# A change to a kernel

A Trainium2 kernel in raw Bass. Each change is traced through the code before it is run; then its result is given, and at the end why.

## The inputs

From the reference program:

~~~python
D_MODEL = 1024
BATCH = 1
SEQ = 1024
DEPTH = 2
CHUNK = 64
SSD_HEADS = 16
SSD_HEAD_DIM = 64
SSD_INNER = SSD_HEADS * SSD_HEAD_DIM
SSD_GROUPS = 2
SSD_STATE = 128
SSD_CONV = 4
SSD_CHUNK = CHUNK
SSD_CONV_DIM = SSD_INNER + 2 * SSD_GROUPS * SSD_STATE
SGU_BLOCK = 128
SGU_GROUPS = 8
SGU_WIDTH = 1024
SGU_GROUP_DIM = SGU_WIDTH // SGU_GROUPS
EVEN_IN = SSD_INNER + SSD_CONV_DIM + SSD_HEADS + 2 * SGU_WIDTH
EVEN_MIX = SSD_INNER + SGU_WIDTH
DIFF_HEADS = 8
DIFF_HEAD_DIM = 64
DIFF_V_DIM = 2 * DIFF_HEAD_DIM
DIFF_QK = DIFF_HEADS * 2 * DIFF_HEAD_DIM
Q_BLOCK = 128
D_FF = 4 * D_MODEL
DEEPNORM_ALPHA = (2 * DEPTH) ** 0.25
DEEPNORM_BETA = (8 * DEPTH) ** -0.25
N_EVEN = (DEPTH + 1) // 2
N_ODD = DEPTH // 2
LN_EPS = 1e-5
kernel_name = 'hybrid_ssd_sgu_diffattn_deepnorm'
~~~

The reference program's inputs, by name, type and shape:

~~~text
x: float32 [1, 1024, 1024]
even_w_in: float32 [1, 1024, 4624]
even_conv_w: float32 [1, 4, 1536]
even_conv_b: float32 [1, 1536]
even_dt_bias: float32 [1, 16]
even_a_log: float32 [1, 16]
even_d: float32 [1, 16]
even_ssd_norm_w: float32 [1, 1024]
even_sgu_ln_g: float32 [1, 1024]
even_sgu_ln_b: float32 [1, 1024]
even_sgu_w: float32 [1, 8, 128, 128]
even_sgu_b: float32 [1, 8, 128]
even_w_out: float32 [1, 2048, 1024]
odd_w_qkv: float32 [1, 1024, 3072]
odd_lambda_q1: float32 [1, 64]
odd_lambda_k1: float32 [1, 64]
odd_lambda_q2: float32 [1, 64]
odd_lambda_k2: float32 [1, 64]
odd_subln_w: float32 [1, 128]
odd_w_out: float32 [1, 1024, 1024]
ln_mix_g: float32 [2, 1024]
ln_mix_b: float32 [2, 1024]
ln_ffn_g: float32 [2, 1024]
ln_ffn_b: float32 [2, 1024]
mlp_w_up: float32 [2, 1024, 4096]
mlp_w_down: float32 [2, 4096, 1024]
~~~

## The kernel

This version passes the check below. Parts that the changes do not touch are left out, as marked.

~~~python
import math
from contextlib import ExitStack, contextmanager
import concourse.bass as bass
from concourse import mybir
F32 = mybir.dt.float32
F32R = mybir.dt.float32r
ALU = mybir.AluOpType
ACT = mybir.ActivationFunctionType
P = 128
D = 1024
SEQ = 1024
KT = D // P
TT = SEQ // P
HALF = 512
F_FF = 4 * D
HEADS = 16
HPT = 2
GROUPS = 2
TPG = KT // GROUPS
CONV = 4
CHUNK = 64
QK = D
SGU_G = 8
DIFF_H = 8
ALPHA = 4.0 ** 0.25
EPS = 1e-5
LAMBDA_INIT = 0.8 - 0.6 * math.exp(-0.3)
SCALE = 64 ** -0.5
NEG = -1e30
SHARED = 46400 // 4 + TT * D
COL_Z, COL_X = 0, D
COL_B = 2 * D
COL_C = COL_B + GROUPS * P
COL_DT = COL_C + GROUPS * P
COL_U = COL_DT + HEADS
COL_V = COL_U + D
N_DT, N_SSD = 0, 1
SSD_TILES = 2 + 2 * TPG
N_SGU = N_SSD + GROUPS * SSD_TILES
N_MLP0 = N_SGU + SGU_G
N_ATT = N_MLP0 + F_FF // P
N_MLP1 = N_ATT + 3 * DIFF_H
N_END = N_MLP1 + F_FF // P
Q_SSD = 0
Q_V = Q_SSD + KT
Q_SGU = Q_V + KT
Q_MLP0 = Q_SGU + SGU_G
Q_ATT = Q_MLP0 + F_FF // P
Q_MLP1 = Q_ATT + DIFF_H
Q_END = Q_MLP1 + F_FF // P
D_SSD = 0
D_SGU = D_SSD + KT // 2
D_MLP0 = D_SGU + SGU_G // 2
D_MLP1 = D_MLP0 + F_FF // P // 2
D_END = D_MLP1 + F_FF // P // 2
H_SGU = KT
H_MLP0 = H_SGU + SGU_G
H_MLP1 = H_MLP0 + F_FF // P
ROW_CW, ROW_CB, ROW_NW, ROW_SUB = 0, CONV * 12, CONV * 12 + 12, CONV * 12 + 20
ROWS = ROW_SUB + 1
SMALL = 11
DA, ACS, DT, DECAY, CHUNKDECAY = range(5)
ORDER = [7, 0, 6, 1, 5, 2, 4, 3]
BLOCKS = TT + 1
GROUP = ((0, 1, 6, 7), (2, 3, 4, 5))
UP_AT = {0: (0, 0), 1: (0, 1), 2: (1, 0), 3: (1, 1), 5: (2, 0), 7: (2, 1)}
SPLIT_AT = {1: 1, 3: 2, 5: 3}
UNITS = [(s, b) for gr in GROUP for s in gr for b in range(2)]
UNITS_AT = {0: (0, 0), 1: (0, 3), 2: (3, 6), 3: (6, 8), 4: (8, 10), 5: (10, 12), 6: (12, 14), 7: (14, 16)}
class Chain:
    def __init__(self, eng, sem):
        self.eng, self.sem, self.k, self.off = eng, sem, 0, 0
    def __call__(self, ins):
        ins.then_inc(self.sem, 1)
        self.k += 1
        self.eng.wait_ge(self.sem, self.off + self.k)
    @contextmanager
    def loop(self, times, steps):
        with self.eng.Fori(0, times) as i:
            off, k = self.off, self.k
            if steps:
                self.off = self.off + i * steps
            yield i
            assert self.k - k == steps, (self.k - k, steps)
            self.off, self.k = off, k + steps * times
class Index:
    def __init__(self, at, off=0, half=0):
        self.at, self.off, self.half = at, off, half
    def __add__(self, k):
        return Index(self.at + k, self.off, self.half)
    def count(self, k, per=1):
        return self.off * per + (self.at * per + k)
    @property
    def slot(self):
        return self.at % 2
    def filled(self):
        return self.half * 16 + 16 * (self.at // 2 + 1)
def build(nc, t, out):
    with ExitStack() as ctx:
        program(nc, ctx, t, out)
def program(nc, ctx, t, out):
    def sb(name, shape, dt=F32, at=None):
        return (at or ctx).enter_context(nc.sbuf_tensor(name, shape, dt))
    def sem(name):
        return ctx.enter_context(nc.semaphore(name))
    act_hi = sb("act_hi", [P, KT, SEQ], F32R)
    act_lo = sb("act_lo", [P, KT, SEQ], F32R)
    at = ExitStack()
    ysq_sum = sb("ysq_sum", [P, GROUPS, SEQ], at=at)
    ysq_new = sb("ysq_new", [P, SEQ], at=at)
    at.close()
    hid_hi = sb("hid_hi", [P, 2, SEQ], F32R)
    hid_lo = sb("hid_lo", [P, 2, SEQ], F32R)
    wu_raw = sb("wu_raw", [P, 2, KT, P])
    wu_hi = sb("wu_hi", [P, 2, KT, P], F32R)
# ... lines 116 to 130 left out
    ostat = sb("ostat", [P, 3, TT])
    def share(*tensors, at=None):
        at = at or ctx
        return [sb(name, shape, dt, at) for name, shape, dt in tensors]
    at = ExitStack()
    big, = share(("big", [P, TT, D], F32), at=at)
    ssd_at = ExitStack()
    upper, negmask, par, parj, parf = share(
        ("upper", [P, P], F32),
        ("negmask", [P, P], F32),
        ("par", [P, TT, 5, HEADS], F32), ("parj", [P, TT, 5, HPT], F32), ("parf", [P, 8], F32), at=ssd_at)
    tmp_at = ExitStack()
    rows, d_rows, d_rep, dtT, dtb, sp, a_row, lrow = share(
        ("rows", [ROWS, P], F32), ("d_rows", [KT, 2], F32), ("d_rep", [KT, P], F32), ("dtT", [HEADS, SEQ], F32),
        ("dtb", [HEADS, 1], F32), ("sp", [P, 6, P], F32), ("a_row", [P, HEADS], F32), ("lrow", [P, 4, 64], F32),
        at=tmp_at)
    tmp_at.close()
    cT, b_tok, cb, cin, xsT, x_dt, x_dec, c_dec, mt, state = share(
        ("cT", [P, SEQ], F32), ("b_tok", [P, TT, P], F32), ("cb", [P, SEQ], F32), ("cin", [P, CONV - 1 + SEQ], F32),
        ("xsT", [P, SEQ], F32), ("x_dt", [P, TT, P], F32), ("x_dec", [P, TT, P], F32), ("c_dec", [P, SEQ], F32),
        ("mt", [P, SEQ], F32), ("state", [P, TT, P], F32), at=tmp_at)
    tmp_at.close()
    ssd_at.close()
    vgam, vbet = share(("vgam", [P, D], F32), ("vbet", [P, D], F32), at=tmp_at)
    tmp_at.close()
    u_t, v_g, ws, wsT, bs = share(("u_t", [P, SEQ], F32), ("v_g", [P, TT, P], F32), ("ws", [P, P], F32),
                                  ("wsT", [P, P], F32), ("bs", [P, P], F32), at=tmp_at)
    tmp_at.close()
    at.close()
    relu_h, sq_h, gam, bet = share(("relu_h", [P, 2, HALF], F32), ("sq_h", [P, 2, HALF], F32),
                                   ("gam", [P, D], F32), ("bet", [P, D], F32), at=at)
    at.close()
    q_hi, q_lo, k_hi, k_lo, v_hi, v_lo, pt_hi, pt_lo = share(
        *[(f"{x}_{y}", [P, SEQ], F32R) for x in "qk" for y in ("hi", "lo")],
        *[(f"{x}_{y}", [P, TT, P], F32R) for x in ("v", "pt") for y in ("hi", "lo")], at=at)
    tab, e01 = share(("tab", [P, SEQ], F32), ("e01", [P, 2, BLOCKS * P], F32), at=at)
    at.close()
    sb("shared", [P, SHARED - TT * D])
    acc = sb("acc", [P, TT, D])
    qs = ((q_hi, q_lo), (hid_hi[:, 1, :], hid_lo[:, 1, :]))
    ks = ((k_hi, k_lo), (wd_hi[:, 1, :], wd_lo[:, 1, :]))
    vT = wd_raw[:, 1, :]
    osq = wd_raw[:, 1, 0:HALF]
    up_ps = [ctx.enter_context(nc.psum_tensor(f"up_ps{i}", [P, SEQ], F32)) for i in range(2)]
    dn_ps = [ctx.enter_context(nc.psum_tensor(f"dn_ps{i}", [P, SEQ], F32)) for i in range(2)]
# ... lines 176 to 198 left out
    ln_std = sem("ln_std")
    ln_done = sem("ln_done")
    dve_step = sem("dve_step")
    act_step = sem("act_step")
# ... lines 203 to 242 left out
    vg_ready = sem("vg_ready")
# ... lines 244 to 278 left out
    def halves(x):
        return x.rearrange("p (b n) -> p b n", b=2)
    def eight(ps):
        return ps[:, :].rearrange("p (k n) -> p k n", k=KT)
    def mlp_load(eng, load, l, n0):
        with eng.Fori(0, F_FF // P // 2) as i:
            for u in range(2):
                load(Index(n0 + u, i * 2, i), t["mlp_w_up"][l], (i * 2 + u) * P)
    def mlp_strips(eng, strip, l, q0):
        with eng.Fori(0, F_FF // P // 2) as i:
            for u in range(2):
                strip(Index(q0 + u, i * 2, i), t["mlp_w_down"][l], i * 2 * P + u * P)
    def ln_load(eng, number, gname, bname, l):
        eng.wait_ge(ln_done, TT * number)
        eng.dma_start(gam[:, :], t[gname][l].partition_broadcast(P)).then_inc(ln_in, 16)
        eng.dma_start(bet[:, :], t[bname][l].partition_broadcast(P)).then_inc(ln_in, 16)
    def ln_order(number):
        return [s for gr in GROUP for s in gr] if number == 3 else list(range(TT))
    def wait_piece(eng, p):
        if p % 4 == 3:
            eng.wait_ge(v_done, TT * (p // 4 + 1))
        else:
            eng.wait_ge(v_piece, p // 4 * 3 + p % 4 + 1)
    def ebuf(s):
        w = (s + 1) * P
        return slice(0, w) if s >= 4 else slice(BLOCKS * P - w, BLOCKS * P)
    def four(ps):
        return ps.rearrange("p (k n) -> p k n", k=4)
    def hid_group(hid, gr):
        pairs = hid[:, 0, :].rearrange("p (a n) -> p a n", n=2 * P)
        return pairs[:, 0:4:3, :] if gr == 0 else pairs[:, 1:3, :]
    def group_ps(ps, gr):
        return ps.rearrange("p (a n) -> p a n", n=2 * P)
    block = ctx.enter_context(nc.Block())
    @block.sync
    def _(sp_):
        def load(n, w, col):
            if n.at >= 2:
                sp_.wait_ge(wu_split, n.count(-1))
            sp_.dma_start(wu_raw[:, n.slot], w.rearrange("(k p) n -> p k n", p=P)[:, :, bass.ds(col, P)]
                          ).then_inc(wu_in[n.slot], 16)
        for i in range(4):
            sp_.dma_start(big[:, 2 * i:2 * i + 2, :], x_tok[:, 2 * i:2 * i + 2, :]).then_inc(x_in[i], 16)
        load(Index(N_DT), w_in, COL_DT)
        for g in range(GROUPS):
# ... lines 324 to 338 left out
        for s in range(TT):
            sp_.wait_ge(ln_done, TT * 4 + s + 1)
            sp_.dma_start(out_tok[:, s, :], acc[:, s, :]).then_inc(out_sent, 16)
        sp_.wait_ge(out_sent, 16 * TT)
    @block.gpsimd
    def _(pool):
        def strip(q, w, row):
            if q.at >= 2:
                pool.wait_ge(wd_split, q.count(-1))
            pool.dma_start(wd_raw[:, q.slot], w[bass.ds(row, P), :]).then_inc(wd_in[q.slot], 16)
        small = [
            (rows[ROW_CW:ROW_CB], t["even_conv_w"][0].rearrange("k (t p) -> (k t) p", p=P)),
# ... lines 351 to 359 left out
        for dst, src in small:
            pool.dma_start(dst, src).then_inc(small_in, 16)
        nc.gpsimd.memset(ident[:, :], 0.0).then_inc(consts, 1)
        nc.gpsimd.memset(upper[:, :], 1.0).then_inc(consts, 1)
        nc.gpsimd.memset(negmask[:, :], 0.0).then_inc(consts, 1)
        nc.gpsimd.memset(ones[:, :], 1.0).then_inc(consts, 1)
        pool.wait_ge(consts, 4)
        nc.gpsimd.affine_select(out=ident[:, :], in_=ident[:, :], compare_op=ALU.not_equal, fill=1.0, base=0,
                                pattern=[[-1, P]], channel_multiplier=1).then_inc(consts, 1)
        for m, fill in ((upper, 0.0), (negmask, NEG)):
            nc.gpsimd.affine_select(out=m[:, :], in_=m[:, :], compare_op=ALU.is_ge, fill=fill, base=0,
                                    pattern=[[1, P]], channel_multiplier=-1).then_inc(consts, 1)
        for j in range(2):
            strip(Index(Q_SSD + j), w_out0, j * P)
        sq_step = Chain(pool, pool_step)
        sq_step(nc.gpsimd.memset(ysq_sum[:, :, :], 0.0))
        for g in range(GROUPS):
            with sq_step.loop(TPG, 2) as j:
                pool.wait_ge(yg_ready, Index(g * TPG, j).count(1))
                y = big[:, bass.ds(j + g * TPG, 1), :].squeeze(1)
                sq_step(nc.gpsimd.tensor_tensor(ysq_new[:, :], y, y, ALU.mult))
                sq_step(nc.gpsimd.tensor_tensor(ysq_sum[:, g, :], ysq_sum[:, g, :], ysq_new[:, :], ALU.add))
        pool.wait_ge(rms_ready, 1)
        pool.dma_start(acc[:, :, :], x_tok).then_inc(acc_in, 16)
        pool.dma_start(vgam[:, :], t["even_sgu_ln_g"][0].partition_broadcast(P)).then_inc(ln_in, 16)
        pool.dma_start(vbet[:, :], t["even_sgu_ln_b"][0].partition_broadcast(P)).then_inc(ln_in, 16)
        for j in range(2, KT):
            strip(Index(Q_SSD + j), w_out0, j * P)
        for b in range(2):
            for kp in range(KT // 2):
                q = Q_V + b * (KT // 2) + kp
                pool.wait_ge(wd_split, q - 1)
                pool.dma_start(halves(wd_raw[:, q % 2]),
                               w_in[2 * kp * P:2 * (kp + 1) * P, COL_V + b * HALF:COL_V + (b + 1) * HALF]
                               .rearrange("(k p) n -> p k n", p=P)).then_inc(wd_in[q % 2], 16)
        pool.wait_ge(ln_done, TT)
        with pool.Fori(0, SGU_G // 2) as i:
            for u in range(2):
                g = i * 2 + u
                pool.dma_start(ws[:, :], t["even_sgu_w"][0].rearrange("g t s -> (g t) s")[bass.ds(g * P, P), :]
                               ).then_inc(g_in, 16)
                pool.dma_start(bs[0:1, :], t["even_sgu_b"][0][bass.ds(g, 1), :]).then_inc(g_in, 16)
                nc.gpsimd.tensor_copy(v_g[:, :, :], big[:, :, bass.ds(g * P, P)]).then_inc(vg_ready, 1)
                strip(Index(Q_SGU + u, i * 2, i), w_out0, i * 2 * P + (D + u * P))
                pool.wait_ge(mix_done, g + 1)
        ln_load(pool, 1, "ln_mix_g", "ln_mix_b", 0)
        mlp_strips(pool, strip, 0, Q_MLP0)
        nc.gpsimd.iota(tab[:, :], pattern=[[-1, SEQ]], base=SEQ - P, channel_multiplier=1,
                       allow_small_or_imprecise_dtypes=True).then_inc(tab_iota, 1)
        ln_load(pool, 2, "ln_ffn_g", "ln_ffn_b", 0)
        def att_strip(q, row):
            pool.wait_ge(wd_split, q.count(0))
            pool.dma_start(wd_raw[:, 0], w_out1[bass.ds(row, P), :]).then_inc(wd_in[q.slot], 16)
        with pool.Fori(0, DIFF_H // 2) as i:
            for u in range(2):
                att_strip(Index(Q_ATT + u, i * 2, i), i * 2 * P + u * P)
        pool.wait_ge(du_done, 2 * TT * DIFF_H)
        pool.wait_ge(wd_split, Q_MLP1)
        ln_load(pool, 3, "ln_mix_g", "ln_mix_b", 1)
        mlp_strips(pool, strip, 1, Q_MLP1)
        ln_load(pool, 4, "ln_ffn_g", "ln_ffn_b", 1)
    @block.tensor
    def _(pe):
        mm = nc.tensor.matmul
        def three(ps, hi, lo, mhi, mlo, start, stop):
            mm(ps, hi, mhi, start=start, stop=False)
            mm(ps, hi, mlo, start=False, stop=False)
            return mm(ps, lo, mhi, start=False, stop=stop)
        def up(n):
            pe.wait_ge(wu_split, n.count(1))
            for b in range(2):
                if n.at >= 2:
                    pe.wait_ge(up_free, n.count(b - 3, 2))
                for k in range(KT):
                    cut = slice(b * HALF, (b + 1) * HALF)
                    last = three(up_ps[n.slot][:, cut], wu_hi[:, n.slot, k, :], wu_lo[:, n.slot, k, :],
                                 act_hi[:, k, cut], act_lo[:, k, cut], k == 0, k == KT - 1)
                last.then_inc(up_done, 1)
        def down(d, width, q, h):
            pe.wait_ge(wd_split, q.count(width))
            for s in range(TT):
                if 8 * d.at + s >= 2:
                    pe.wait_ge(dn_free, d.count(s - 1, TT))
                for c in range(width):
                    if s == 0:
                        pe.wait_ge(hid_ready, h.count(c + 1))
                    w, row, tok = (q + c).slot, (c if width == 2 else q.slot), slice(s * P, (s + 1) * P)
                    for st, mv in ((hid_hi, wd_hi), (hid_hi, wd_lo), (hid_lo, wd_hi)):
                        for b in range(2):
                            cut = slice(b * HALF, (b + 1) * HALF)
                            last = mm(dn_ps[s % 2][:, cut], st[:, row, tok], mv[:, w, cut],
                                      start=(c == 0 and (st, mv) == (hid_hi, wd_hi)),
                                      stop=(c == width - 1 and st is hid_lo))
                last.then_inc(dn_done, 1)
        def transposes(src, number):
            for x, s in enumerate(ln_order(number)):
# ... lines 456 to 459 left out
                else:
                    pe.wait_ge(ln_done, TT * number + x + 1)
                for k in range(KT):
                    last = nc.tensor.transpose(up_ps[x % 2][:, k * P:(k + 1) * P], src[:, s, k * P:(k + 1) * P],
# ... lines 464 to 484 left out
        def feature_tile(g, j, more):
            J = Index(g * TPG, j)
            xn = Index(N_SSD + g * SSD_TILES + 2, j * 2, j)
            def running_sums(head, ps):
                for c in range(TT):
                    last = mm(ps[:, c * P:(c + 1) * P], parj[:, c, DA, head:head + 1].broadcast_to([P, P]),
                              upper[:, :], start=True, stop=True, skip_group_check=True)
                last.then_inc(cum_done, 1)
# ... lines 493 to 525 left out
        for g in range(GROUPS):
            n = N_SSD + g * SSD_TILES
            if g:
                pe.wait_ge(y_read, 5 * g)
            up(Index(n + 1))
            pe.wait_ge(silu_done, 6 * g + 1)
            if g == 0:
# ... lines 533 to 539 left out
            last.then_inc(bt_done, 1)
            up(Index(n + 2))
            turns = TPG - g
            with pe.Fori(0, turns) as j:
                feature_tile(g, j, True)
            if g:
                feature_tile(g, turns, False)
        for g in range(GROUPS):
            pe.wait_ge(pool_step, 1 + 2 * TPG * (g + 1))
# ... lines 549 to 560 left out
                for kk in range(2):
                    k = 2 * kp + kk
                    cut = slice(kk * HALF, (kk + 1) * HALF)
                    for s in range(TT):
                        if b and k == 0:
                            pe.wait_ge(v_evac, s + 1)
                        tok = slice(s * P, (s + 1) * P)
                        ps = (up_ps, dn_ps)[s // 4][s % 4 // 2][:, (s % 2) * HALF:(s % 2 + 1) * HALF]
                        last = three(ps, act_hi[:, k, tok], act_lo[:, k, tok], wd_hi[:, q % 2, cut],
                                     wd_lo[:, q % 2, cut], k == 0, k == KT - 1)
                        if k == KT - 1:
                            last.then_inc(v_done, 1)
                if k < KT - 1:
                    last.then_inc(v_piece, 1)
        pe.wait_ge(v_evac, 2 * TT)
        with pe.Fori(0, SGU_G // 2) as i:
            for u in range(2):
                g = Index(u, i * 2)
                up(Index(N_SGU + u, i * 2, i))
                pe.wait_ge(g_in, g.count(32, 32))
                if u:
                    pe.wait_ge(uy_ready, g.count(0))
                else:
                    pe.wait_ge(dn_free, Index(D_SGU, i).count(0, TT))
                nc.tensor.transpose(dn_ps[0][:, 0:P], ws[:, :], ident[:, :]).then_inc(ws_t, 1)
                for b in range(2):
                    mm(dn_ps[1][:, b * HALF:(b + 1) * HALF].rearrange("p (c t) -> p c t", t=P), ones[0:1, :],
                       bs[0:1, :].unsqueeze(1).broadcast_to([1, HALF // P, P]), start=True, stop=False,
                       skip_group_check=True)
                pe.wait_ge(ws_ready, g.count(1))
                pe.wait_ge(vg_ready, g.count(1))
                for b in range(TT):
                    last = mm(dn_ps[1][:, b * P:(b + 1) * P], v_g[:, b, :], wsT[:, :], start=False, stop=True,
                              skip_group_check=True)
                last.then_inc(mix_done, 1)
            down(Index(D_SGU, i), 2, Index(Q_SGU, i * 2, i), Index(H_SGU, i * 2))
        def mlp(n0, q0, d0, h0):
            with pe.Fori(0, F_FF // P // 2) as i:
                for u in range(2):
                    up(Index(n0 + u, i * 2, i))
                down(Index(d0, i), 2, Index(q0, i * 2, i), Index(h0, i * 2))
        transposes(acc, 1)
        mlp(N_MLP0, Q_MLP0, D_MLP0, H_MLP0)
        transposes(acc, 2)
        pt_ps, o_ps = up_ps[0][:, 0:HALF], up_ps[0][:, HALF:SEQ]
        fill_ps, unit_ps = up_ps[1][:, 0:HALF], up_ps[1][:, HALF:SEQ]
        def up_half(n, b):
            if b == 0:
                pe.wait_ge(wu_split, n.count(1))
            pe.wait_ge(up_free, n.count(b, 2))
            for k in range(KT):
                last = three(fill_ps, wu_hi[:, n.slot, k, :], wu_lo[:, n.slot, k, :],
                             act_hi[:, k, b * HALF:(b + 1) * HALF], act_lo[:, k, b * HALF:(b + 1) * HALF],
                             k == 0, k == KT - 1)
            last.then_inc(up_done, 1)
        def scores(parity, k):
            s = ORDER[k]
            width = (s + 1) * P
            (qh, ql), (kh, kl) = qs[parity], ks[parity]
            for m in range(2):
                d = slice(m * 64, (m + 1) * 64)
                for at in range(0, width, HALF):
                    cut = slice(at, min(at + HALF, width))
                    last = three(dn_ps[m][:, cut], qh[d, s * P:(s + 1) * P], ql[d, s * P:(s + 1) * P],
                                 kh[d, cut], kl[d, cut], True, True)
            last.then_inc(s_done, 1)
        def units(H, at, to):
            for x in range(at, to):
                s, b = UNITS[x]
                pe.wait_ge(du_free, H.count(x, 2 * TT)) if H.at or x else None
                for st, mv in ((hid_hi, wd_hi), (hid_hi, wd_lo), (hid_lo, wd_hi)):
                    last = mm(unit_ps, st[:, 0, s * P:(s + 1) * P], mv[:, 0, b * HALF:(b + 1) * HALF],
                              start=(mv is wd_hi and st is hid_hi), stop=(st is hid_lo))
                last.then_inc(du_done, 1)
        def sums_of_squares(H, gr):
            pe.wait_ge(osq_done, H.count(gr + 1, 2))
            for c in range(4):
                last = mm(unit_ps[:, c:c + 1], osq[:, c * P:(c + 1) * P], ones[:, 0:1], start=True, stop=True,
                          skip_group_check=True)
            last.then_inc(osum_done, 1)
        def head(H, parity, n, down, more):
            prev = H + -1
            for k in range(TT):
                s = ORDER[k]
                K = k
# ... lines 646 to 730 left out
    def _(act):
        fn = nc.scalar.activation
        def round_up_weights(n):
            act.wait_ge(wu_in[n.slot], n.filled())
            if n.at >= 2:
                act.wait_ge(up_done, n.count(-2, 2))
            fn(wu_hi[:, n.slot], wu_raw[:, n.slot], ACT.Copy).then_inc(wu_rounded, 1)
        def round_strip(q):
            act.wait_ge(wd_in[q.slot], q.filled())
            fn(wd_hi[:, q.slot], wd_raw[:, q.slot], ACT.Copy).then_inc(wd_rounded, 1)
        def round_act(number, x):
            act.wait_ge(tr_done, TT * number + x + 1)
            s = ln_order(number)[x]
            fn(act_hi[:, :, s * P:(s + 1) * P], eight(up_ps[x % 2]), ACT.Copy).then_inc(tr_rounded, 1)
        def deviation(number, x):
            act.wait_ge(ln_var, TT * number + x + 1)
            m = moments[:, ln_order(number)[x], 2:3]
            fn(m, m, ACT.Sqrt).then_inc(ln_std, 1)
# ... lines 749 to 771 left out
        def conv_in(n, conv):
            for b in range(2):
                act.wait_ge(up_done, n.count(b + 1, 2))
                if b == 0 and conv.at >= 1:
                    act.wait_ge(conv_done, conv.count(0))
                fn(cin[:, CONV - 1 + b * HALF:CONV - 1 + (b + 1) * HALF], up_ps[n.slot][:, b * HALF:(b + 1) * HALF],
                   ACT.Copy).then_inc(up_free, 1)
        def silu_conv(conv, x):
            act.wait_ge(conv_done, conv.count(1))
            fn(x, x, ACT.Silu).then_inc(silu_done, 1)
        act.wait_ge(par_ready, 2)
        for g in range(GROUPS):
# ... lines 784 to 794 left out
            def feature_tile(j, more):
                J = Index(g * TPG, j)
# ... lines 797 to 805 left out
                for head in range(HPT):
# ... lines 807 to 813 left out
                    fn(c_dec[:, :], dn_ps[1 - head][:, :], ACT.Exp).then_inc(cexp_done, 1)
                if more:
                    round_up_weights(xn + 3)
            turns = TPG - g
            with act.Fori(0, turns) as j:
                feature_tile(j, True)
            if g:
                feature_tile(turns, False)
        act.wait_ge(rms_var, 1)
        fn(rms[:, :, :], rms[:, :, :], ACT.Sqrt).then_inc(rms_std, 1)
        for c in range(2):
            round_strip(Index(Q_SSD + c))
        for m in range(KT // 2):
            if m:
                act.wait_ge(dn_done, TT * (D_SSD + m))
            for c in range(2):
                j = 2 * m + c
                if m:
                    round_strip(Index(Q_SSD + j))
                fn(hid_hi[:, c, :], big[:, j, :], ACT.Copy, scale=feat[:, ROW_NW + j:ROW_NW + j + 1]
                   ).then_inc(hid_rounded, 1)
            if m == 0:
                act.wait_ge(acc_in, 16)
                for s in range(TT):
                    fn(acc[:, s, :], acc[:, s, :], ACT.Copy, scale=ALPHA).then_inc(acc_ready, 1)
        def v_out(b):
            for s in range(TT):
                act.wait_ge(v_done, b * TT + s + 1)
                ps = (up_ps, dn_ps)[s // 4][s % 4 // 2][:, (s % 2) * HALF:(s % 2 + 1) * HALF]
                fn(big[:, s, b * HALF:(b + 1) * HALF], ps, ACT.Gelu).then_inc(v_evac, 1)
        for p in range(KT):
            if p < 2:
                act.wait_ge(dn_done, TT * D_SGU)
            else:
                wait_piece(act, p - 2)
            if p == KT // 2 + 1:
                v_out(0)
            round_strip(Index(Q_V + p))
        v_out(1)
        for s in range(TT):
            deviation(0, s)
        with act.Fori(0, SGU_G // 2) as i:
            for u in range(2):
                n = Index(N_SGU + u, i * 2, i)
                h = Index(KT + u, i * 2)
                round_up_weights(n + 1)
                act.wait_ge(dn_done, Index(D_SGU, i).count(0, TT))
                round_strip(Index(Q_SGU + u, i * 2, i))
                act.wait_ge(hid_ready, h.count(0))
                for b in range(2):
                    act.wait_ge(up_done, n.count(b + 1, 2))
                    fn(u_t[:, b * HALF:(b + 1) * HALF], up_ps[n.slot][:, b * HALF:(b + 1) * HALF], ACT.Gelu
                       ).then_inc(up_free, 1)
                act.wait_ge(uy_ready, Index(u, i * 2).count(1))
                fn(hid_hi[:, u, :], u_t[:, :], ACT.Copy).then_inc(hid_rounded, 1)
        def mlp(n0, q0, d0, h0, l):
            def turn(i, last):
                for u in range(2):
                    n = Index(n0 + u, i * 2, i)
                    h = Index(h0 + u, i * 2)
                    tile = Index(l * (F_FF // P) + u, i * 2)
                    if not (last and u):
                        round_up_weights(n + 1)
                    act.wait_ge(dn_done, Index(d0, i).count(0, TT))
                    round_strip(Index(q0 + u, i * 2, i))
                    act.wait_ge(hid_ready, h.count(0))
                    for b in range(2):
                        cut = slice(b * HALF, (b + 1) * HALF)
                        act.wait_ge(up_done, n.count(b + 1, 2))
                        fn(relu_h[:, b, :], up_ps[n.slot][:, cut], ACT.Relu).then_inc(up_free, 1)
                        act.wait_ge(up_free, n.count(b + 1, 2))
                        fn(hid_hi[:, u, cut], relu_h[:, b, :], ACT.Square).then_inc(sq_rounded, 1)
            turns = F_FF // P // 2
            with act.Fori(0, turns - l) as i:
                turn(i, False)
            if l:
                turn(turns - 1, True)
        def norm(number):
            for x in range(TT):
                deviation(number, x)
            if number < 4:
                for x, s in enumerate(ln_order(number)):
                    round_act(number, x)
                    fn(acc[:, s, :], acc[:, s, :], ACT.Copy, scale=ALPHA).then_inc(acc_ready, 1)
        norm(1)
        mlp(N_MLP0, Q_MLP0, D_MLP0, H_MLP0, 0)
        norm(2)
        pt_ps, o_ps = up_ps[0][:, 0:HALF], up_ps[0][:, HALF:SEQ]
        fill_ps = up_ps[1][:, 0:HALF]
        def half_out(n, c, b, parity):
            if c < 2:
                act.wait_ge(up_done, (n + c).count(b + 1, 2))
                fn((qs, ks)[c][parity][0][:, b * HALF:(b + 1) * HALF], fill_ps, ACT.Copy).then_inc(qkv_rounded, 1)
        def weights(H, k, parity):
            act.wait_ge(negmax, H.count(k + 1, TT))
            for m in range(2):
                e = e01[:, m, ebuf(ORDER[k])]
                last = fn(e, e, ACT.Exp, bias=cols[:, 2 + m:3 + m], scale=SCALE, accum_out=cols[:, 4 + m:5 + m])
            last.then_inc(e_done, 1)
        def group_out(H, gr):
            act.wait_ge(o_done, H.count(gr + 1, 2))
            fn(osq, o_ps, ACT.Square).then_inc(osq_done, 1)
            fn(hid_group(hid_hi, gr), group_ps(o_ps, gr), ACT.Copy, scale=feat[:, ROW_SUB:ROW_SUB + 1]
               ).then_inc(hid_rounded_att, 1)
        def deviations(H):
            act.wait_ge(os_ready, H.count(1))
            fn(ostat[:, 1, :], ostat[:, 1, :], ACT.Sqrt).then_inc(os_std, 1)
        def head(H, parity, n, down, more):
            prev = H + -1
            for k in range(TT):
                w = ORDER[k] + 1
                def last_blocks():
                    if w > 4:
                        act.wait_ge(ptb_done, H.count(k // 2 + 1, 4))
                        fn(pt_hi[:, 4:w, :], four(pt_ps)[:, 0:w - 4, :], ACT.Copy).then_inc(ptb_rounded, 1)
# ... lines 929 to 957 left out
        def round_att_strip(H):
            q = Index(Q_ATT + H.at, H.off, H.half)
            act.wait_ge(wd_in[q.slot], q.filled())
            fn(wd_hi[:, 0], wd_raw[:, 0], ACT.Copy).then_inc(wd_rounded, 1)
# ... lines 962 to 981 left out
    def _(dve):
        ts, tt, stt = nc.vector.tensor_scalar, nc.vector.tensor_tensor, nc.vector.scalar_tensor_tensor
        step = Chain(dve, dve_step)
        def split_up_weights(n):
            dve.wait_ge(wu_rounded, n.count(1))
            tt(wu_lo[:, n.slot], wu_raw[:, n.slot], wu_hi[:, n.slot], ALU.subtract).then_inc(wu_split, 1)
        def split_strip(q):
            dve.wait_ge(wd_rounded, q.count(1))
            tt(wd_lo[:, q.slot], wd_raw[:, q.slot], wd_hi[:, q.slot], ALU.subtract).then_inc(wd_split, 1)
        def split_act(number, x):
            dve.wait_ge(tr_rounded, TT * number + x + 1)
            s = ln_order(number)[x]
            cut = slice(s * P, (s + 1) * P)
            tt(act_lo[:, :, cut], eight(up_ps[x % 2]), act_hi[:, :, cut], ALU.subtract).then_inc(tr_split, 1)
        def half_stats(s, b, src):
            nc.vector.bn_stats(stats[:, s, b, :], src[:, s, b * HALF:(b + 1) * HALF]).then_inc(stats_done, 1)
        def variance(number, x, src, first=0):
            s = ln_order(number)[x]
            m = moments[:, s]
            for b in range(first, 2):
                half_stats(s, b, src)
            dve.wait_ge(stats_done, 2 * (TT * number + x + 1) if number else TT + x + 1)
            step(nc.vector.bn_aggr(m[:, 0:2], stats[:, s].rearrange("p b c -> p (b c)")))
            ts(m[:, 2:3], m[:, 1:2], EPS, None, ALU.add).then_inc(ln_var, 1)
        def add_down(d, scale=None, norm=None):
            for s in range(TT):
                dve.wait_ge(dn_done, d.count(s + 1, TT))
# ... lines 1009 to 1018 left out
            if norm:
                dve.wait_ge(dn_free, d.count(TT, TT))
                variance(norm, TT - 1, acc)
        def norm(number, src, gain, bias):
            dve.wait_ge(ln_in, 32 * (number + 1))
            for x, s in enumerate(ln_order(number)):
                m = moments[:, s]
                dve.wait_ge(ln_std, TT * number + x + 1)
                nc.vector.reciprocal(m[:, 3:4], m[:, 2:3])
                step(stt(src[:, s, :], src[:, s, :], m[:, 0:1], gain[:, :], ALU.subtract, ALU.mult))
                stt(src[:, s, :], src[:, s, :], m[:, 3:4], bias[:, :], ALU.mult, ALU.add).then_inc(ln_done, 1)
                if x and 0 < number < 4:
                    split_act(number, x - 1)
            if 0 < number < 4:
                split_act(number, TT - 1)
# ... lines 1034 to 1048 left out
        dve.wait_ge(sp_act, 1)
        ts(one_e, e, 1.0, None, ALU.add).then_inc(sp_dve, 1)
        dve.wait_ge(sp_dve, 1)
        step(ts(rest, one_e, -1.0, None, ALU.add))
# ... lines 1053 to 1060 left out
        def ch(x):
            return x.rearrange("p (c h) -> p c h", h=HEADS)
# ... lines 1063 to 1071 left out
        def feature_params(tile):
            step(nc.vector.tensor_copy(parf[:, 0:CONV + 1], feat[:, 0:ROW_NW].rearrange("p (k f) -> p k f", f=12)
                                       [:, :, bass.ds(tile, 1)].squeeze(2)))
        def conv(n, x):
            dve.wait_ge(up_free, n.count(2, 2))
            step(ts(x, cin[:, 0:SEQ], parf[:, 0:1], parf[:, CONV:CONV + 1], ALU.mult, ALU.add))
            for k in range(1, CONV):
                ins = stt(x, cin[:, k:k + SEQ], parf[:, k:k + 1], x, ALU.mult, ALU.add)
                step(ins) if k < CONV - 1 else ins.then_inc(conv_done, 1)
        def decay_products(J, head):
            dve.wait_ge(mexp_done, J.count(head + 1, HPT))
            tt(mt[:, :], mt[:, :], cb[:, :], ALU.mult)
            dve.wait_ge(cexp_done, J.count(head + 1, HPT))
            tt(c_dec[:, :], c_dec[:, :], cT[:, :], ALU.mult).then_inc(mc_ready, 1)
        def tile_heads(first):
            nc.vector.tensor_copy(parj[:, :, :, :], par[:, :, :, bass.ds(first, HPT)]).then_inc(parj_ready, 1)
        dve.wait_ge(par_ready, 2)
        tile_heads(0)
        step(nc.vector.memset(cin[:, 0:CONV - 1], 0.0))
        for g in range(GROUPS):
# ... lines 1092 to 1103 left out
            def feature_tile(j, more):
                J = Index(g * TPG, j)
# ... lines 1106 to 1111 left out
                for head in range(HPT):
# ... lines 1113 to 1138 left out
                    else:
                        decay_products(J, 1)
                if more:
                    tile_heads(j * HPT + (g * TPG + 1) * HPT)
                    split_up_weights(xn + 3)
                dve.wait_ge(y_done, J.count(HPT, HPT))
                stt(xsT[:, :], xsT[:, :], parf[:, 5:6], up_ps[0][:, :], ALU.mult, ALU.add).then_inc(y_read, 1)
                dve.wait_ge(y_read, J.count(g + 2))
                dve.wait_ge(up_free, (xn + 1).count(2, 2))
                y = big[:, bass.ds(j + g * TPG, 1), :].squeeze(1)
                tt(y, y, xsT[:, :], ALU.mult).then_inc(yg_ready, 1)
            turns = TPG - g
            with step.loop(turns, 11) as j:
                feature_tile(j, True)
            if g:
                feature_tile(turns, False)
        dve.wait_ge(ysq_used, 1)
        ts(rms[:, :, :].rearrange("p g s -> p (g s)"), dn_ps[0][:, 0:GROUPS * TT], 1.0 / (TPG * P), EPS,
# ... lines 1157 to 1160 left out
        for m in range(KT // 2):
            for c in range(2):
                j = 2 * m + c
                split_strip(Index(Q_SSD + j))
                dve.wait_ge(hid_rounded, j + 1)
                stt(hid_lo[:, c, :], big[:, j, :], feat[:, ROW_NW + j:ROW_NW + j + 1], hid_hi[:, c, :],
                    ALU.mult, ALU.subtract).then_inc(hid_ready, 1)
            if m == 0:
                dve.wait_ge(acc_ready, TT)
            add_down(Index(D_SSD + m), lambda s: rms[:, m // 2, s:s + 1])
        for p in range(KT):
            split_strip(Index(Q_V + p))
            if p > KT // 2:
                for s in range((p - 5) * 3, min((p - 4) * 3, TT)):
                    dve.wait_ge(v_evac, s + 1)
                    half_stats(s, 0, big)
        for s in range(TT):
            dve.wait_ge(v_evac, TT + s + 1)
            variance(0, s, big, 1)
        norm(0, big, vgam, vbet)
        step(nc.vector.memset(wsT[64:P, 0:64], 0.0))
        def sgu(i, norm):
            for u in range(2):
                n = Index(N_SGU + u, i * 2, i)
                g = Index(u, i * 2)
                split_up_weights(n + 1)
                split_strip(Index(Q_SGU + u, i * 2, i))
                dve.wait_ge(ws_t, g.count(1))
                nc.vector.tensor_copy(wsT[0:64, :], dn_ps[0][0:64, 0:P])
                nc.vector.tensor_copy(wsT[64:P, 64:P], dn_ps[0][64:P, 64:P]).then_inc(ws_ready, 1)
                dve.wait_ge(up_free, n.count(2, 2))
                dve.wait_ge(mix_done, g.count(1))
                tt(u_t[:, :], u_t[:, :], dn_ps[1][:, :], ALU.mult).then_inc(uy_ready, 1)
                dve.wait_ge(hid_rounded, Index(KT + u, i * 2).count(1))
                tt(hid_lo[:, u, :], u_t[:, :], hid_hi[:, u, :], ALU.subtract).then_inc(hid_ready, 1)
            add_down(Index(D_SGU, i), norm=norm)
        with dve.Fori(0, SGU_G // 2 - 1) as i:
            sgu(i, None)
        sgu(SGU_G // 2 - 1, 1)
        norm(1, acc, gam, bet)
        def mlp(n0, q0, d0, l):
            dve.wait_ge(acc_ready, TT * (1 + n0_round[n0]))
            def turn(i, last=False):
                for u in range(2):
                    n = Index(n0 + u, i * 2, i)
                    tile = Index(l * (F_FF // P) + u, i * 2)
                    if not (last and u and l):
                        split_up_weights(n + 1)
                    split_strip(Index(q0 + u, i * 2, i))
                    for b in range(2):
                        cut = slice(b * HALF, (b + 1) * HALF)
                        dve.wait_ge(up_free, n.count(b + 1, 2))
                        tt(sq_h[:, b, :], relu_h[:, b, :], relu_h[:, b, :], ALU.mult).then_inc(sq_done, 1)
                        dve.wait_ge(sq_done, tile.count(b + 1, 2))
                        dve.wait_ge(sq_rounded, tile.count(b + 1, 2))
                        ins = tt(hid_lo[:, u, cut], sq_h[:, b, :], hid_hi[:, u, cut], ALU.subtract)
                    ins.then_inc(hid_ready, 1)
                add_down(Index(d0, i), norm=2 + 2 * l if last else None)
            turns = F_FF // P // 2
            with dve.Fori(0, turns - 1) as i:
                turn(i)
            turn(turns - 1, last=True)
        n0_round = {N_MLP0: 1, N_MLP1: 3}
        mlp(N_MLP0, Q_MLP0, D_MLP0, 0)
        norm(2, acc, gam, bet)
        dve.wait_ge(tab_iota, 1)
        step(ts(e01[:, 0, 0:SEQ], tab[:, :], -0.5 / SCALE, None, ALU.mult))
        step(stt(tab[:, :], tab[:, :], 0.5 / SCALE, e01[:, 0, 0:SEQ], ALU.mult, ALU.min))
        step(nc.vector.memset(tab[0:64, SEQ - 64:SEQ], NEG))
        pt_ps, o_ps = up_ps[0][:, 0:HALF], up_ps[0][:, HALF:SEQ]
        fill_ps, unit_ps = up_ps[1][:, 0:HALF], up_ps[1][:, HALF:SEQ]
        def half_out(n, H, c, b, parity):
            cut = slice(b * HALF, (b + 1) * HALF)
            if c < 2:
                hi, lo = (qs, ks)[c][parity]
                dve.wait_ge(qkv_rounded, H.count(2 * c + b + 1, 4))
                tt(lo[:, cut], fill_ps, hi[:, cut], ALU.subtract).then_inc(up_free, 1)
            else:
                dve.wait_ge(up_done, (n + c).count(b + 1, 2))
                nc.vector.tensor_copy(vT[:, cut], fill_ps).then_inc(up_free, 1)
        def biased(H, k):
            w = (ORDER[k] + 1) * P
            dve.wait_ge(s_done, H.count(k + 1, TT))
            nc.vector.memset(spare[:, :], 0.0)
            for m in range(2):
                last = nc.vector.tensor_tensor_reduce(e01[:, m, ebuf(ORDER[k])], dn_ps[m][:, 0:w], tab[:, SEQ - w:SEQ],
                                                      1.0, -3e38, ALU.add, ALU.max, cols[:, m:m + 1])
            last.then_inc(s_biased, 1)
            dve.wait_ge(s_biased, H.count(k + 1, TT))
            ts(cols[:, 2:4], cols[:, 0:2], -SCALE, None, ALU.mult).then_inc(negmax, 1)
        def combine(H, k, parity):
            s = ORDER[k]
            dve.wait_ge(e_done, H.count(k + 1, TT))
            nc.vector.reciprocal(inv0[:, parity, s:s + 1], cols[:, 4:5])
            step(nc.vector.reciprocal(cols[:, 6:7], cols[:, 5:6]))
            step(stt(cols[:, 7:8], cols[:, 4:5], lam[:, 3:4], cols[:, 6:7], ALU.mult, ALU.mult))
            stt(e01[:, 0, ebuf(s)], e01[:, 1, ebuf(s)], cols[:, 7:8], e01[:, 0, ebuf(s)], ALU.mult, ALU.add
                ).then_inc(attn_ready, 1)
        def group_lo(H, gr):
            dve.wait_ge(hid_rounded_att, H.count(gr + 1, 2))
            stt(hid_group(hid_lo, gr), group_ps(o_ps, gr), feat[:, ROW_SUB:ROW_SUB + 1], hid_group(hid_hi, gr),
                ALU.mult, ALU.subtract).then_inc(o_read, 1)
        def group_sums(H, gr, parity):
            at = 4 * gr
            dve.wait_ge(osum_done, H.count(gr + 1, 2))
            for lo in range(2):
                g2 = GROUP[gr][2 * lo]
                step(tt(ostat[:, 0, g2:g2 + 2], unit_ps[:, 2 * lo:2 * lo + 2], inv0[:, parity, g2:g2 + 2], ALU.mult))
                last = tt(ostat[:, 0, g2:g2 + 2], ostat[:, 0, g2:g2 + 2], inv0[:, parity, g2:g2 + 2], ALU.mult)
            last.then_inc(os_dve, 1)
        def factors(H, parity):
            dve.wait_ge(os_dve, H.count(2, 2))
            ts(ostat[:, 1, :], ostat[:, 0, :], 1.0 / P, EPS, ALU.mult, ALU.add).then_inc(os_ready, 1)
            dve.wait_ge(os_std, H.count(1))
            step(nc.vector.reciprocal(ostat[:, 1, :], ostat[:, 1, :]))
            step(stt(ostat[:, 2, :], ostat[:, 1, :], 1.0 - LAMBDA_INIT, inv0[:, parity, :], ALU.mult, ALU.mult))
        def units(H, at, to):
            for x in range(at, to):
                s, b = UNITS[x]
                cut = slice(b * HALF, (b + 1) * HALF)
                dve.wait_ge(du_done, H.count(x + 1, 2 * TT))
                if H.at:
                    dve.wait_ge(du_free, (H + -1).count(x + 1, 2 * TT))
                stt(acc[:, s, cut], unit_ps, ostat[:, 2, s:s + 1], acc[:, s, cut], ALU.mult, ALU.add
                    ).then_inc(du_free, 1)
        def split_att_strip(H):
            dve.wait_ge(wd_rounded, Index(Q_ATT + H.at, H.off).count(1))
            tt(wd_lo[:, 0], wd_raw[:, 0], wd_hi[:, 0], ALU.subtract).then_inc(wd_split, 1)
        def head(H, parity, n, down, more):
            prev = H + -1
            for k in range(TT):
                w = ORDER[k] + 1
                def first_blocks():
                    dve.wait_ge(pt_rounded, H.count(k + 1, TT))
                    tt(pt_lo[:, 0:min(w, 4), :], four(pt_ps)[:, 0:min(w, 4), :], pt_hi[:, 0:min(w, 4), :], ALU.subtract
                       ).then_inc(pt_ready, 1)
# ... lines 1297 to 1304 left out
                def last_blocks():
                    dve.wait_ge(ptb_rounded, H.count(k // 2 + 1, 4))
                    tt(pt_lo[:, 4:w, :], four(pt_ps)[:, 0:w - 4, :], pt_hi[:, 4:w, :], ALU.subtract
                       ).then_inc(ptb_ready, 1)
# ... lines 1309 to 1374 left out
_INS = ['x', 'even_w_in', 'even_conv_w', 'even_conv_b', 'even_dt_bias', 'even_a_log', 'even_d', 'even_ssd_norm_w',
# ... lines 1376 to 1378 left out
def kernel(**inputs):
# ... lines 1380 to 1384 left out
    for name in _INS:
        a = np.ascontiguousarray(inputs[name])
        arrays[f"in_{name}"] = a
        aps[name] = nc.dram_tensor(f"in_{name}", a.shape, mybir.dt.from_np(a.dtype), kind="ExternalInput").ap()
    out = nc.dram_tensor("out", arrays["in_x"].shape, F32, kind="ExternalOutput").ap()
# ... lines 1390 to 1393 left out
~~~

## The check

Each version is built for the chip and then run in the instruction-level simulator with its race detector on. The run must end, and the outputs must be finite and agree with the reference within bounds. A version can fail by a data race, a semaphore race, a deadlock, NaN or inf, wrong values, a read of memory that it has not written, or a refusal by the build. The simulator fills memory that was never written with NaN and refuses most reads of bytes that still belong to an earlier tile.

## Change 1, to the kernel above

~~~diff
--- before.py
+++ after.py
@@ -153,8 +153,9 @@
     ssd_at.close()
     vgam, vbet = share(("vgam", [P, D], F32), ("vbet", [P, D], F32), at=tmp_at)
     tmp_at.close()
-    u_t, v_g, ws, wsT, bs = share(("u_t", [P, SEQ], F32), ("v_g", [P, TT, P], F32), ("ws", [P, P], F32),
-                                  ("wsT", [P, P], F32), ("bs", [P, P], F32), at=tmp_at)
+    u_t, wsT, _, v_g, ws, bs = share(
+        ("u_t", [P, SEQ], F32), ("wsT", [P, P], F32), ("under_vbet", [P, D - P], F32), ("v_g", [P, TT, P], F32),
+        ("ws", [P, P], F32), ("bs", [P, P], F32), at=tmp_at)
     tmp_at.close()
     at.close()
     relu_h, sq_h, gam, bet = share(("relu_h", [P, 2, HALF], F32), ("sq_h", [P, 2, HALF], F32),
@@ -392,15 +393,17 @@
                 pool.dma_start(halves(wd_raw[:, q % 2]),
                                w_in[2 * kp * P:2 * (kp + 1) * P, COL_V + b * HALF:COL_V + (b + 1) * HALF]
                                .rearrange("(k p) n -> p k n", p=P)).then_inc(wd_in[q % 2], 16)
-        pool.wait_ge(ln_done, TT)
         with pool.Fori(0, SGU_G // 2) as i:
             for u in range(2):
                 g = i * 2 + u
                 pool.dma_start(ws[:, :], t["even_sgu_w"][0].rearrange("g t s -> (g t) s")[bass.ds(g * P, P), :]
                                ).then_inc(g_in, 16)
                 pool.dma_start(bs[0:1, :], t["even_sgu_b"][0][bass.ds(g, 1), :]).then_inc(g_in, 16)
-                nc.gpsimd.tensor_copy(v_g[:, :, :], big[:, :, bass.ds(g * P, P)]).then_inc(vg_ready, 1)
                 strip(Index(Q_SGU + u, i * 2, i), w_out0, i * 2 * P + (D + u * P))
+                for b in range(2):
+                    pool.wait_ge(ln_done, TT // 2 * (b + 1))
+                    nc.gpsimd.tensor_copy(v_g[:, 4 * b:4 * b + 4, :], big[:, 4 * b:4 * b + 4, bass.ds(g * P, P)]
+                                          ).then_inc(vg_ready, 1)
                 pool.wait_ge(mix_done, g + 1)
         ln_load(pool, 1, "ln_mix_g", "ln_mix_b", 0)
         mlp_strips(pool, strip, 0, Q_MLP0)
@@ -573,10 +576,11 @@
                 if k < KT - 1:
                     last.then_inc(v_piece, 1)
         pe.wait_ge(v_evac, 2 * TT)
-        with pe.Fori(0, SGU_G // 2) as i:
+        for u in range(2):
+            up(Index(N_SGU + u))
+        def sgu(i, more):
             for u in range(2):
                 g = Index(u, i * 2)
-                up(Index(N_SGU + u, i * 2, i))
                 pe.wait_ge(g_in, g.count(32, 32))
                 if u:
                     pe.wait_ge(uy_ready, g.count(0))
@@ -588,12 +592,17 @@
                        bs[0:1, :].unsqueeze(1).broadcast_to([1, HALF // P, P]), start=True, stop=False,
                        skip_group_check=True)
                 pe.wait_ge(ws_ready, g.count(1))
-                pe.wait_ge(vg_ready, g.count(1))
+                pe.wait_ge(vg_ready, g.count(2, 2))
                 for b in range(TT):
                     last = mm(dn_ps[1][:, b * P:(b + 1) * P], v_g[:, b, :], wsT[:, :], start=False, stop=True,
                               skip_group_check=True)
                 last.then_inc(mix_done, 1)
+                if more:
+                    up(Index(N_SGU + 2 + u, i * 2, i))
             down(Index(D_SGU, i), 2, Index(Q_SGU, i * 2, i), Index(H_SGU, i * 2))
+        with pe.Fori(0, SGU_G // 2 - 1) as i:
+            sgu(i, True)
+        sgu(SGU_G // 2 - 1, False)
         def mlp(n0, q0, d0, h0):
             with pe.Fori(0, F_FF // P // 2) as i:
                 for u in range(2):
@@ -849,14 +858,17 @@
             if p == KT // 2 + 1:
                 v_out(0)
             round_strip(Index(Q_V + p))
+        round_up_weights(Index(N_SGU + 1))
         v_out(1)
         for s in range(TT):
             deviation(0, s)
-        with act.Fori(0, SGU_G // 2) as i:
+        act.wait_ge(ln_done, TT)
+        def sgu(i, more):
             for u in range(2):
                 n = Index(N_SGU + u, i * 2, i)
                 h = Index(KT + u, i * 2)
-                round_up_weights(n + 1)
+                if more or u == 0:
+                    round_up_weights(n + 2)
                 act.wait_ge(dn_done, Index(D_SGU, i).count(0, TT))
                 round_strip(Index(Q_SGU + u, i * 2, i))
                 act.wait_ge(hid_ready, h.count(0))
@@ -866,6 +878,9 @@
                        ).then_inc(up_free, 1)
                 act.wait_ge(uy_ready, Index(u, i * 2).count(1))
                 fn(hid_hi[:, u, :], u_t[:, :], ACT.Copy).then_inc(hid_rounded, 1)
+        with act.Fori(0, SGU_G // 2 - 1) as i:
+            sgu(i, True)
+        sgu(SGU_G // 2 - 1, False)
         def mlp(n0, q0, d0, h0, l):
             def turn(i, last):
                 for u in range(2):
@@ -1174,16 +1189,19 @@
                 for s in range((p - 5) * 3, min((p - 4) * 3, TT)):
                     dve.wait_ge(v_evac, s + 1)
                     half_stats(s, 0, big)
+        split_up_weights(Index(N_SGU + 1))
         for s in range(TT):
             dve.wait_ge(v_evac, TT + s + 1)
             variance(0, s, big, 1)
         norm(0, big, vgam, vbet)
+        dve.wait_ge(ln_done, TT)
         step(nc.vector.memset(wsT[64:P, 0:64], 0.0))
         def sgu(i, norm):
             for u in range(2):
                 n = Index(N_SGU + u, i * 2, i)
                 g = Index(u, i * 2)
-                split_up_weights(n + 1)
+                if norm is None or u == 0:
+                    split_up_weights(n + 2)
                 split_strip(Index(Q_SGU + u, i * 2, i))
                 dve.wait_ge(ws_t, g.count(1))
                 nc.vector.tensor_copy(wsT[0:64, :], dn_ps[0][0:64, 0:P])
~~~

### Trace

1. The hunks in order.
 - Layout: `u_t, wsT, under_vbet, v_g, ws, bs` in a new order.
 - Pool: `pool.wait_ge(ln_done, TT)` goes. `v_g` is copied in two halves behind `ln_done` 4 and 8, and `vg_ready` rises twice per group.
 - PE: two `up` calls move ahead of the loop, later ones follow each mix, the last trip is peeled, and `vg_ready` is waited with `count(2, 2)`.
 - ACT: `round_up_weights` runs one tile earlier, with a new `ln_done` wait and a peeled trip.
 - DVE: `split_up_weights` runs one tile earlier, with a new `ln_done` wait before the `wsT` memset.

2. Layout, in floats after `big` (8192 floats). `vgam` is [0,1024) and `vbet` is [1024,2048). The new tensors are `u_t` [0,1024), `wsT` [1024,1152), pad [1152,2048), `v_g` [2048,3072), `ws` [3072,3200), `bs` [3200,3328). `shared` takes 46400//4 = 11600 floats from the base of `big`, so `acc` starts at 11600-8192 = 3408 on this scale. The end at 3328 leaves 80 floats, or 320 bytes, before the live `acc`. `u_t` now overlies `vgam`, `wsT` overlies `vbet`, and the other three overlie neither.

3. Does an early DMA into `ws` or `bs` hit a live buffer? The removed wait stood before it. In the SSD layout the fixed part is 128+128+640+80+8 = 984 floats, so `cT` ends at 2008, `b_tok` at 3032 and `cb` at 4056. `ws` and `bs` therefore lie over `cb`, and partly over the older `lrow`. The printed `cb` use is `tt(mt[:, :], mt[:, :], cb[:, :], ALU.mult)` on DVE in the SSD tiles. Pool has by then passed `rms_ready` and `wd_split` up to 14, which DVE increments after those tiles. The same `cb` bytes above 3408 already receive `acc` behind `rms_ready`. On later trips `pool.wait_ge(mix_done, g + 1)` precedes the next `ws` write, and PE reaches `mix_done` after its transpose and bias matmuls. No live reader remains.

4. The early strip. For q=16, `strip` waits `wd_split >= 15`, meaning strips 0 to 14 are split, and 14 was the last in slot 0. Strip 17 waits 16 and strip 18 waits 17, the latter given by DVE's split of strip 16 in the SGU. `round_strip(16)` on ACT comes after `v_out(1)`, which waited `v_done` 16, so PE has finished reading `wd_hi` for V. Safe.

5. The `v_g` halves. DVE's `norm(0)` goes through s = 0..7 and puts `ln_done` on the second `stt` of each row. The Trainium skill's PSUM page says the VectorE queue is strict FIFO, so 4 means rows 0..3 are finished. Pool copies `big[:, 0:4]` while DVE may write rows 4 and up; these are disjoint. The destination [2048,2560) misses `vbet`, which DVE still reads. Its old bytes are `b_tok`'s and `cb`'s, whose readers precede V. The second copy waits 8. On trips g >= 1 both waits are already met, and `mix_done` g+1 guards overwriting `v_g`. PE's wait: g = `Index(u, i*2)`, `count(2, 2)` = 2·(2i)+2u+2, which gives 2 at g=0, 8 at g=3 and 16 at g=7. That equals every increment issued up to that group, so the order in which the two copies complete does not matter.

6. PE prologue. N_SGU = 1+2·10 = 21. `up(21)` uses slot 1, waits `wu_split >= 22` and `up_free` 39+b. `up(22)` uses slot 0, waits `wu_split >= 23` and `up_free` 41, 42. Tiles 0..20 free 42 in all, agreeing with DVE's wait of 44 after tile 21. V also used these banks, but `pe.wait_ge(v_evac, 2 * TT)` precedes both calls.

7. Who provides split 23? ACT's added `round_up_weights(Index(22))` waits `wu_in[0]` >= 16·12 = 192 and `up_done >= 42`, that is tile 20, the last user of slot 0. Neither depends on V. DVE's `split_up_weights(22)` follows its eighth strip split and waits `wu_rounded >= 23`. ACT issues that rounding before `v_out(1)`, so DVE's later `v_evac` waits cannot close a cycle. The load of 22 waits `wu_split >= 21`. The sync loop that issues it is left out; the printed `load` holds only that wait.

8. Can the SGU loop deadlock? Trip i=0, u=0: ACT rounds 23 (`up_done >= 44`, from `up(21)`) and DVE splits it. PE does the transpose, bias and mix 1, then `up(23)`, needing `wu_split >= 24` and `up_free` 43, 44. Those frees come from ACT's Gelu of tile 21, which waits `up_done` 43 and 44, not PE's later work. DVE waits `up_free` 44 and `mix_done` 1, then gives `uy_ready` 1.
 u=1: PE waits `uy_ready` 1 and `g_in` 64, given by Pool after mix 1. ACT rounds 24 with `up_done >= 46`, already supplied by `up(22)`. After mix 2, `up(24)` needs `wu_split` 25 and `up_free` 45, 46; ACT's Gelu of 22 waits `hid_ready` 9, which DVE gives at the end of u=0. PE then runs `down`. No edge points back.

9. Middle trip i=1, u=0: ACT rounds 25 with `up_done >= 48`, supplied by `up(23)` on trip 0. The Gelu waits `dn_done >= 40`, supplied by the preceding `down`. `up(25)` waits `up_free` 47, 48 from that Gelu. It proceeds.

10. Last trips. PE at i=2 runs `up(27)` and `up(28)`; i=3 runs none. ACT and DVE at i=2 handle 27 and 28; at i=3 only u=0 acts, on 29 = N_MLP0, with `up_done >= 56` from `up(27)`. The MLP begins at n+1 = 30, and `up(29)` finds `wu_split` 30. No tile is skipped or doubled. `Index(23+u, i*2, i).filled()` is 16·(12+i) for at=23 and 16·(13+i) for at=24, right for each slot's load count.

11. Is `u_t` written while `vgam` is read? ACT now has `act.wait_ge(ln_done, TT)` after all eight `deviation` calls, so DVE's `ln_std` waits are fed first. The Gelu into `u_t` thus follows every `gain` read. Later Gelus wait `hid_ready`, after the previous `u_t` readers. As for `wsT` over `vbet`: the skill's VectorE page warns that two DVE instructions without a semaphore are not ordered for data. Here `dve.wait_ge(ln_done, TT)` stands between the last `vbet` read and the memset, and the `wsT` copies follow it.

12. PSUM. The early transpose and bias use `dn_ps`, emptied of V by `v_evac` 16 and guarded by `dn_free` 32. `up(23)` half 0 may write one bank of `up_ps[1]` while ACT reads the other half, a different 2 KiB bank. The `mix` banks in `dn_ps[1]` are read by DVE before `hid_ready` opens `down`. No collision.

13. Afterwards, `ln_load` 1 writes `gam` over `big` rows after `mix_done` 8; PE had waited `vg_ready` 16, so both final copies have finished reading. New operands are SBUF copies on Pool and slices of existing shapes, all legal. `transposes` and `add_down` are partly left out and unchanged by the diff.

14. Weighing: no fault is found. The riskiest new access is Pool's half copy of `v_g` during `norm(0)`, closed by `pool.wait_ge(ln_done, TT // 2 * (b + 1))` and the pad that keeps `v_g` off `vbet`. The remaining doubt is the unseen sync loop. The forecast is that the version should pass.

Verdict before the run: it passes the check (chance of passing: 90 in 100).

### Result

The version passed the check.

## Why change 1 passed

A near version failed with a data race:

~~~text
RaceCondition: Single-core race (core 0)
WRITE(wsT) without proper synchronization with prior op READ(vbet) which is DVE instruction #542, but this WRITE is only synchronized with DVE instructions through #541.
[cut]
~~~

From that version to this one:

~~~diff
--- before.py
+++ after.py
@@ -1195,4 +1195,5 @@
             variance(0, s, big, 1)
         norm(0, big, vgam, vbet)
+        dve.wait_ge(ln_done, TT)
         step(nc.vector.memset(wsT[64:P, 0:64], 0.0))
         def sgu(i, norm):
~~~

The easiest place to break is the same-engine reuse of `vbet` by `wsT`. The code's layout puts `vbet` at floats [1024,2048) after `big` and the moved `wsT` at [1024,1152). In `norm(0, big, vgam, vbet)` the last row issues `step(stt(...))`, which is waited on, and then a final `stt` that reads `bias[:, :]`, here `vbet`. That final `stt` only raises `ln_done`; inside this norm nothing waits on it afterwards. The next DVE instruction is the memset of `wsT[64:P, 0:64]`, over bytes just read.

`dve.wait_ge(ln_done, TT)` closes this: the eighth increment belongs to that final `stt`. The near version lacks only this line. Its message names WRITE(`wsT`) against READ(`vbet`) by DVE #542, synchronized only through #541: likely the final `stt` and the stepped one before it. The deciding rule comes from the message: the checker does not accept issue order on DVE as synchronization for this write after a read.

Before the change `wsT` came after `u_t`, `v_g` and `ws`, at [2176,2304), clear of `vbet`, so placement protected it. What the near version would do on a chip is not run.

The trace in hindsight. The forecast was right. Step 11 decided it, naming the pair and the wait; step 14 ranked the `v_g` half copy as riskier, but the near run failed on `wsT`.

Step 11 is false in "are not ordered for data": the VectorE page's warning is measured for a same-engine read after write, while this is a write after a read, which the message settles.

Step 5 is false in "Its old bytes are `b_tok`'s and `cb`'s" if said of [2048,2560): of the two, only `b_tok` [2008,3032) lies there; `cb` starts at 3032.

Steps 7 and 14 left the unseen sync loop open; the pass settles that it feeds these loads in this run.

To carry over. When a buffer is moved onto bytes that an earlier instruction of the same DVE stream reads, check for a wait that covers the very last such reader, or an explicit drain, before the first write, because a wait on the instruction before it does not satisfy the race detector.
